# A change to a kernel

A Trainium2 kernel in Tile. Each change is traced through the code before it is run; then its result is given, and at the end why.

## The inputs

From the reference program:

~~~python
D_MODEL = 1024
BATCH = 1
SEQ = 256
DEPTH = 2
HEAD_DIM = 64
ROPE_THETA = 10000.0
RET_HEADS = 4
RET_DK = 64
RET_DV = 64
RET_CHUNK = 128
SWA_Q_HEADS = 6
SWA_KV_HEADS = 2
SWA_WINDOW = 128
SWA_BLOCK = 128
MLA_HEADS = 6
MLA_Q_RANK = 384
MLA_KV_RANK = 256
MLA_NOPE = 64
MLA_ROPE = 32
MLA_V = 64
MLA_BLOCK = 128
RET_W = RET_HEADS * RET_DV
SWA_W = SWA_Q_HEADS * HEAD_DIM
MLA_W = MLA_HEADS * MLA_V
D_MIX = RET_W + SWA_W + MLA_W
IN_SIZES = (
    RET_HEADS * RET_DK,
    RET_HEADS * RET_DK,
    RET_W,
    RET_W,
    SWA_Q_HEADS * HEAD_DIM,
    SWA_KV_HEADS * HEAD_DIM,
    SWA_KV_HEADS * HEAD_DIM,
    MLA_Q_RANK,
    MLA_KV_RANK,
    MLA_ROPE,
)
IN_COLS = sum(IN_SIZES)
N_EXPERTS = 16
N_GROUPS = 4
EXPERTS_PER_GROUP = N_EXPERTS // N_GROUPS
TOP_K = 2
D_EXPERT = 256
DEEPNORM_ALPHA = (2 * DEPTH) ** 0.25
DEEPNORM_BETA = (8 * DEPTH) ** -0.25
LN_EPS = 1e-5
RMS_EPS = 1e-6
NEG_INF = -1e30
kernel_name = "hymba_style_ret_swa_mla_grouped_moe_deepnorm"
def setup_inputs(seed: int = 0) -> dict:
    key = jax.random.key(seed)
    ks = jax.random.split(key, 20)
    f32 = jnp.float32
    nrm = lambda k, shape, s: jax.random.normal(k, shape, f32) * s
    return {
        "x": nrm(ks[0], (BATCH, SEQ, D_MODEL), 1.0),
        "w_in": nrm(ks[1], (DEPTH, D_MODEL, IN_COLS), D_MODEL ** -0.5),
        "ret_gn_w": 1.0 + nrm(ks[2], (DEPTH, RET_W), 0.02),
        "swa_sinks": nrm(ks[3], (DEPTH, SWA_Q_HEADS), 0.5),
        "mla_q_norm_w": 1.0 + nrm(ks[4], (DEPTH, MLA_Q_RANK), 0.02),
        "mla_kv_norm_w": 1.0 + nrm(ks[5], (DEPTH, MLA_KV_RANK), 0.02),
        "mla_w_uq": nrm(ks[6], (DEPTH, MLA_Q_RANK, MLA_HEADS * (MLA_NOPE + MLA_ROPE)), MLA_Q_RANK ** -0.5),
        "mla_w_ukv": nrm(ks[7], (DEPTH, MLA_KV_RANK, MLA_HEADS * (MLA_NOPE + MLA_V)), MLA_KV_RANK ** -0.5),
        "w_out": nrm(ks[8], (DEPTH, D_MIX, D_MODEL), DEEPNORM_BETA * D_MIX ** -0.5),
        "ln1_g": 1.0 + nrm(ks[9], (DEPTH, D_MODEL), 0.02),
        "ln1_b": nrm(ks[10], (DEPTH, D_MODEL), 0.02),
        "router_w": nrm(ks[11], (D_MODEL, N_EXPERTS), D_MODEL ** -0.5),
        "router_bias": nrm(ks[12], (N_EXPERTS,), 0.01),
        "exp_w_gate_up": nrm(ks[13], (DEPTH, N_EXPERTS, D_MODEL, 2 * D_EXPERT), D_MODEL ** -0.5),
        "exp_w_down": nrm(ks[14], (DEPTH, N_EXPERTS, D_EXPERT, D_MODEL), DEEPNORM_BETA * D_EXPERT ** -0.5),
        "ln2_g": 1.0 + nrm(ks[15], (DEPTH, D_MODEL), 0.02),
        "ln2_b": nrm(ks[16], (DEPTH, D_MODEL), 0.02),
    }
def setup_inputs(seed=0):
    import zlib
    import numpy as np
    out = dict(_drawn_inputs(seed))
    spreads = {}
    factors = {'ret_gn_w': 8.0, 'swa_sinks': 8.0, 'mla_q_norm_w': 6.004, 'mla_kv_norm_w': 5.941}
    for name, (base, spread) in spreads.items():
        noise = np.random.default_rng([zlib.crc32(name.encode()), seed]).standard_normal(out[name].shape)
        drawn = base * np.exp(spread * noise) if base else spread * noise
        out[name] = __import__('jax').numpy.asarray(drawn.astype(out[name].dtype))
    for name, factor in factors.items():
        out[name] = (out[name] * factor).astype(out[name].dtype)
    return out
~~~

## The kernel

This version passes the check below.

~~~python
import math
from contextlib import ExitStack
import numpy as np
import concourse.bass as bass
import concourse.tile as tile
from concourse import mybir
from concourse._compat import with_exitstack
F32 = mybir.dt.float32
F32R = mybir.dt.float32r
BF = mybir.dt.bfloat16
I32 = mybir.dt.int32
AF = mybir.ActivationFunctionType
OP = mybir.AluOpType
AX = mybir.AxisListType
DEPTH, D, S, C = 2, 1024, 256, 2336
NE, F = 16, 256
ALPHA = (2 * DEPTH) ** 0.25
LN_EPS, RMS_EPS = 1e-5, 1e-6
NEG = -1e30
CAP = 32
BIG, PICK = 1e30, 2e30
MLA_SCALE = 96.0 ** -0.5
SWA_SCALE = 0.125
K_COSR, K_SINR, K_COSM, K_SINM = 0, 128, 256, 320
K_ID, K_CAUS, K_WIN, K_DEC, K_TRI, K_SLOT, K_RANK = 384, 512, 640, 896, 1920, 2048, 2080
K_N = 2112
def constants():
    f = np.float32
    out = np.zeros((128, K_N), f)
    def trig(d, oc, os):
        inv = f(10000.0) ** (-np.arange(0, d, 2, dtype=f) / f(d))
        for t in range(2):
            ang = (np.arange(128, dtype=f) + f(128 * t))[:, None] * inv.astype(f)[None, :]
            c, s = np.cos(ang).astype(f), np.sin(ang).astype(f)
            out[:, oc + t * d:oc + (t + 1) * d] = np.concatenate([c, c], 1)
            out[:, os + t * d:os + (t + 1) * d] = np.concatenate([-s, s], 1)
    trig(64, K_COSR, K_SINR)
    trig(32, K_COSM, K_SINM)
    i = np.arange(128)
    out[:, K_ID:K_ID + 128] = np.eye(128)
    out[:, K_CAUS:K_CAUS + 128] = np.where(i[None, :] <= i[:, None], 0, NEG)
    out[:, K_WIN:K_WIN + 128] = np.where(i[None, :] > i[:, None], 0, NEG)
    out[:, K_WIN + 128:K_WIN + 256] = out[:, K_CAUS:K_CAUS + 128]
    for h in range(4):
        lg = math.log(1.0 - 2.0 ** (-5.0 - h))
        rel = (i[None, :] - i[:, None]).astype(np.float64)
        o = K_DEC + 256 * h
        out[:, o:o + 128] = np.where(rel >= 0, np.exp(np.maximum(rel, 0) * lg), 0) * 0.125
        out[:, o + 128:o + 256] = np.exp((128 + rel) * lg) * 0.125
    out[:, K_TRI:K_TRI + 128] = (i[:, None] < i[None, :])
    out[:, K_SLOT:K_SLOT + 32] = np.arange(1, 33)
    out[:, K_RANK:K_RANK + 16] = BIG
    return out
class Arena:
    def __init__(self, n):
        self.segs = [[0, n, 0]]
        self.used = {}
        self.clock = 0
    def take(self, n, top=False):
        fit = [s for s in self.segs if s[1] >= n]
        if not fit:
            return None
        if top:
            s = max(fit, key=lambda s: s[0])
        else:
            low = [s for s in fit if s[0] < LOW]
            after = [s for s in low if s[0] >= self.clock]
            s = (after or low or fit)[0]
            self.clock = s[0] + n
        if top:
            off = s[0] + s[1] - n
        else:
            off = s[0]
            s[0] += n
        s[1] -= n
        if s[1] == 0:
            self.segs.remove(s)
        self.used[off] = n
        return off
    def give(self, off):
        n = self.used.pop(off)
        self.segs.append([off, n, 0])
        self.segs.sort()
        out = []
        for s in self.segs:
            if out and out[-1][0] + out[-1][1] == s[0]:
                out[-1][1] += s[1]
            else:
                out.append(s)
        self.segs = out
class Buf:
    def __init__(self, nc, base, arena, n, name, top=False):
        self.off = arena.take(n, top)
        assert self.off is not None, (name, n, arena.segs)
        self.nc, self.base, self.arena, self.n, self.name, self.t = nc, base, arena, n, name, {}
    def whole(self, dt):
        if dt not in self.t:
            w = 2 if dt == BF else 1
            h = self.nc.alloc_sbuf_tensor_at(self.name + {F32: "", F32R: "_r", BF: "_b"}[dt], [128, self.n * w], dt,
                                             offset=self.base + 4 * self.off)
            self.t[dt] = h.ap()
        return self.t[dt]
    @property
    def ap(self):
        return self.whole(F32)
    def v(self, a=0, b=None, *dims, r=False):
        p = self.whole(F32R if r else F32)[:, a:self.n if b is None else b]
        if len(dims) == 2:
            p = p.rearrange("p (a b) -> p a b", b=dims[1])
        elif len(dims) == 3:
            p = p.rearrange("p (a b c) -> p a b c", b=dims[1], c=dims[2])
        return p
    def part(self, a, b, dt):
        if (a, b, dt) not in self.t:
            h = self.nc.alloc_sbuf_tensor_at(f"{self.name}_{a}_{b}_{dt.name}", [128, b - a], dt,
                                             offset=self.base + 4 * (self.off + a))
            self.t[a, b, dt] = h.ap()
        return self.t[a, b, dt]
    def free(self):
        self.arena.give(self.off)
def f_(ap):
    return ap.bitcast(F32)
def dram(ap, off, dims):
    return bass.AP(tensor=ap.tensor, offset=ap.offset + off, ap=[list(d) for d in dims])
ARENA = 53200
UNIT = 4096
LOW = ARENA - 10 * UNIT
@with_exitstack
def hybrid_decoder_kernel(ctx: ExitStack, tc: tile.TileContext, x, w_in, ret_gn_w, swa_sinks,
                          mla_q_norm_w, mla_kv_norm_w, mla_w_uq, mla_w_ukv, w_out, ln1_g, ln1_b,
                          router_w, router_bias, exp_w_gate_up, exp_w_down, ln2_g, ln2_b, const, out,
                          probe=None):
    nc = tc.nc
    psum = ctx.enter_context(tc.tile_pool(name="ps", bufs=1, space=bass.MemoryType.PSUM))
    base = (nc.sbuf_base + 31) // 32 * 32
    nc.alloc_sbuf_tensor("slab", [128, ARENA], F32)
    P = psum.tile([128, 8, 512], F32, name="psum")
    arena = Arena(ARENA)
    nb = [0]
    def alloc(n, name, top=None):
        if top is None:
            top = n >= 4096
        nb[0] += 1
        return Buf(nc, base, arena, n, f"{name}_{nb[0]}", top)
    act, dve, pe, gp = nc.scalar, nc.vector, nc.tensor, nc.gpsimd
    def copy(e, o, i):
        if e is act:
            act.activation(o, i, AF.Copy)
        else:
            e.tensor_copy(o, i)
    hb = [None]
    Xb = alloc(2048, "x")
    X = Xb.v(0, None, 2, 1024)
    KB = alloc(K_N, "const")
    IDB = alloc(128, "ident")
    ident = IDB.ap
    nc.sync.dma_start(ident, const[:, K_ID:K_ID + 128])
    for t in range(2):
        nc.sync.dma_start(X[:, t], dram(x, 128 * t * D, [[D, 128], [1, D]]))
    def kc(o, n):
        return KB.v(o, o + n)
    def w_src(key):
        kind, l, i = key
        if kind == "in":
            c0, n = i
            return 8 * n, [(0, 8 * n, (8, n), dram(w_in, l * D * C + c0, [[C, 128], [128 * C, 8], [1, n]]))]
        if kind == "u":
            return 3264, [(0, 1728, (3, 576), dram(mla_w_uq, l * 384 * 576, [[576, 128], [128 * 576, 3], [1, 576]])),
                          (1728, 3264, (2, 768), dram(mla_w_ukv, l * 256 * 768, [[768, 128], [128 * 768, 2], [1, 768]]))]
        if kind == "out":
            return 4096, [(0, 4096, (4, 1024), dram(w_out, (l * D + 512 * i) * D, [[D, 128], [128 * D, 4], [1, D]]))]
        if kind == "gu":
            u, h = i
            o = (l * NE + 2 * u) * D * 2 * F + 512 * h * 2 * F
            return 4096, [(0, 4096, (2, 4, 512), dram(exp_w_gate_up, o, [[512, 128], [D * 512, 2], [128 * 512, 4], [1, 512]]))]
        o = (l * NE + 2 * i) * F * D
        return 4096, [(0, 4096, (2, 2, 1024), dram(exp_w_down, o, [[D, 128], [F * D, 2], [128 * D, 2], [1, D]]))]
    B3, B4, B2, B0, B1 = (1536, 512), (2048, 288), (1024, 512), (0, 512), (512, 512)
    stream = []
    for l in range(DEPTH):
        stream += [("in", l, B3), ("in", l, B4), ("u", l, 0), ("in", l, B2), ("in", l, B0), ("in", l, B1),
                   ("out", l, 0), ("out", l, 1)]
        for u in range(8):
            stream += [("gu", l, (u, 0)), ("gu", l, (u, 1)), ("dn", l, u)]
    stream.reverse()
    W = {}
    live = [0]
    limit = [2]
    def pump(n=None):
        if n is not None:
            limit[0] = n
        while stream and live[0] < limit[0] * UNIT:
            n, parts = w_src(stream[-1])
            key = stream.pop()
            b = alloc(UNIT, "w", True)
            live[0] += b.n
            for a, z, dims, src in parts:
                o = b.v(a, z, *dims)
                if key == ("in", 0, B3):
                    for k in range(0, 8, 2):
                        nc.sync.dma_start(o[:, k:k + 2], dram(src, 128 * C * k, [src.ap[0], [src.ap[1][0], 2], src.ap[2]]))
                elif len(dims) == 3:
                    for e in range(dims[0]):
                        nc.sync.dma_start(o[:, e], bass.AP(tensor=src.tensor, offset=src.offset + e * src.ap[1][0],
                                                           ap=[src.ap[0], src.ap[2], src.ap[3]]))
                else:
                    nc.sync.dma_start(o, src)
            W[key] = b
    def wfree(key):
        b = W.pop(key)
        live[0] -= b.n
        b.free()
        pump()
    W_need = lambda key: W[key]
    pump(2)
    nc.sync.dma_start(KB.ap, const)
    small = alloc(64, "small")
    rbias = small.v(0, 16)
    mhalf = small.v(16, 32)
    dve.memset(mhalf, -0.5)
    nc.scalar.dma_start(rbias, dram(router_bias, 0, [[0, 128], [1, NE]]))
    rwb = alloc(128, "router")
    rw = rwb.v(0, None, 8, 16)
    nc.scalar.dma_start(rw, dram(router_w, 0, [[NE, 128], [128 * NE, 8], [1, NE]]))
    par = alloc(64, "par")
    rows = alloc(1024, "rows")
    nrow = alloc(128, "nrow")
    gbA = alloc(2048, "gb")
    gnb = alloc(256, "gn")
    gnr = alloc(256, "gnr")
    hstep = [0]
    def hchunk(n):
        i = hstep[0] % 4
        hstep[0] += 1
        return hb[0].v(1024 * i, 1024 * i + n, r=True)
    trb = alloc(64, "tri")
    CM = alloc(256, "caus2")
    acc_i = [0]
    mis_i = [0]
    def acc():
        acc_i[0] += 1
        return (acc_i[0] - 1) % 4
    def mis():
        mis_i[0] += 1
        return 4 + (mis_i[0] - 1) % 4
    def transpose(o, i, n=128):
        pe.transpose(o, i, ident[:n, :n] if n != 128 else ident)
    def load_rows(l):
        for i, src in enumerate((ln1_g, ln1_b, ln2_g, ln2_b)):
            nc.scalar.dma_start(rows.ap[32 * i:32 * i + 1], dram(src, l * D, [[D, 1], [1, D]]))
        nc.scalar.dma_start(gnr.ap[0:1], dram(ret_gn_w, l * 256, [[256, 1], [1, 256]]))
    def norm_rows(i):
        for j in range(2):
            gp.partition_broadcast(gbA.v(1024 * j, 1024 * j + 1024), rows.ap[64 * i + 32 * j:64 * i + 32 * j + 1])
    st = alloc(384, "stats")
    st_i = [0]
    def stat(n):
        if st_i[0] + n > 384:
            st_i[0] = 0
        o = st_i[0]
        st_i[0] += n
        return st.v(o, o + n)
    def rstd(var, eps, n, scale=1.0):
        a, b = stat(n), stat(n)
        dve.tensor_scalar(a, var, scale, eps, op0=OP.mult, op1=OP.add)
        gp.tensor_tensor(b, a, mhalf[:, 0:n], op=OP.pow)
        return b
    lnst = alloc(24, "lnst").v(0, None, 2, 12)
    def ln_stats(t, j):
        dve.bn_stats(lnst[:, t, 6 * j:6 * j + 6], X[:, t, 512 * j:512 * j + 512])
    def layer_norm(t, gb):
        mv = stat(2)
        dve.bn_aggr(mv, lnst[:, t].rearrange("p (a b) -> p a b", b=6))
        rs = rstd(mv[:, 1:2], LN_EPS, 1)
        for j in range(2):
            z = X[:, t, 512 * j:512 * j + 512]
            dve.scalar_tensor_tensor(z, z, mv[:, 0:1], gb.v(512 * j, 512 * j + 512), op0=OP.subtract, op1=OP.mult)
            dve.scalar_tensor_tensor(z, z, rs, gb.v(1024 + 512 * j, 1536 + 512 * j), op0=OP.mult, op1=OP.add)
    def split_T(src_of, t, n_k, H, L, scale=None):
        tt = slice(128 * t, 128 * t + 128)
        for k0 in range(0, n_k, 4):
            m = min(4, n_k - k0)
            b = mis()
            for a in range(m):
                transpose(P[:, b, a * 128:a * 128 + 128], src_of(k0 + a))
            if scale is None:
                pv = P[:, b, :128 * m].rearrange("p (a b) -> p a b", b=128)
                act.activation(H[:, k0:k0 + m, tt], pv, AF.Copy)
                dve.tensor_sub(L[:, k0:k0 + m, tt], pv, f_(H[:, k0:k0 + m, tt]))
            else:
                for a in range(m):
                    pv = P[:, b, 128 * a:128 * a + 128]
                    sc = scale[:, k0 + a:k0 + a + 1]
                    act.activation(H[:, k0 + a, tt], pv, AF.Copy, scale=sc)
                    dve.scalar_tensor_tensor(L[:, k0 + a, tt], pv, sc, f_(H[:, k0 + a, tt]), op0=OP.mult, op1=OP.subtract)
    def split_w(b, o, n, h=None):
        h = hchunk(n) if h is None else h
        w, wl = b.v(o, o + n), b.part(o, o + n, F32R)
        act.activation(h, w, AF.Copy)
        dve.tensor_sub(wl, w, f_(h))
        return h, wl
    def mm3(o, xh, xl, wh, wl, first, last):
        pe.matmul(o, xh, wh, start=first, stop=False)
        pe.matmul(o, xh, wl, start=False, stop=False)
        pe.matmul(o, xl, wh, start=False, stop=last)
    def rope(o, i, cos, sin, nh, d):
        h = d // 2
        t2 = alloc(nh * d, "rope")
        tv = t2.v(0, None, nh, d)
        cb = cos[:, None, :].to_broadcast([128, nh, d])
        for s in range(2):
            dve.tensor_mul(tv[:, :, s * h:s * h + h], i[:, :, h - s * h:d - s * h],
                           sin[:, None, s * h:s * h + h].to_broadcast([128, nh, h]))
        dve.tensor_mul(o, i, cb)
        gp.tensor_tensor(o, o, tv, op=OP.add)
        t2.free()
    def mixers(l):
        hb[0] = alloc(4096, "h")
        XHL = alloc(4096, "xT")
        XH, XL = XHL.v(0, 2048, 8, 256, r=True), XHL.v(2048, 4096, 8, 256, r=True)
        for t in range(2):
            split_T(lambda k: X[:, t, 128 * k:128 * k + 128], t, 8, XH, XL)
        pump(5)
        gq, gkv, sink = par.v(0, 3), par.v(3, 5), par.v(8, 14)
        nc.scalar.dma_start(nrow.ap[0:3], dram(mla_q_norm_w, l * 384, [[128, 3], [1, 128]]))
        nc.scalar.dma_start(nrow.ap[3:5], dram(mla_kv_norm_w, l * 256, [[128, 2], [1, 128]]))
        b = mis()
        transpose(P[:, b, 0:5], nrow.ap[0:5], 5)
        copy(act, par.v(0, 5), P[:, b, 0:5])
        nc.scalar.dma_start(sink, dram(swa_sinks, l * 6, [[0, 128], [1, 6]]))
        sink8 = par.v(16, 22)
        gp.tensor_scalar(sink8, sink, 1.0 / SWA_SCALE, 1.0, op0=OP.mult, op1=OP.mult)
        load_rows(l)
        gp.partition_broadcast(gnb.ap, gnr.ap[0:1])
        norm_rows(0)
        def project(blk, evac):
            n = blk[1]
            b = W[("in", l, blk)]
            banks = [acc(), acc()]
            for k0 in range(0, 8, 2):
                h, lo = split_w(b, k0 * n, 2 * n)
                for k in (k0, k0 + 1):
                    wh, wl = (y[:, (k - k0) * n:(k - k0 + 1) * n] for y in (h, lo))
                    for t in range(2):
                        mm3(P[:, banks[t], :n], XH[:, k, 128 * t:128 * t + 128], XL[:, k, 128 * t:128 * t + 128],
                            wh, wl, k == 0, k == 7)
            for t in range(2):
                evac(t, P[:, banks[t], :n])
            wfree(("in", l, blk))
        def rms(t, p, n, dst):
            junk = alloc(n, "junk")
            ss = stat(1)
            act.activation(junk.ap, p, AF.Square, accum_out=ss)
            rs = rstd(ss, RMS_EPS, 1, 1.0 / n)
            act.activation(dst, p, AF.Copy, scale=rs)
            junk.free()
        SV = alloc(256, "sv")
        sv = SV.v(0, None, 2, 128)
        CQ = alloc(768, "cq")
        cq = CQ.v(0, None, 2, 384)
        CKV = alloc(512, "ckv")
        ckv = CKV.v(0, None, 2, 256)
        KPE = alloc(64, "kpe")
        kpe = KPE.v(0, None, 2, 32)
        def ev3(t, p):
            copy(dve, sv[:, t], p[:, 0:128])
            rms(t, p[:, 128:512], 384, cq[:, t])
        def ev4(t, p):
            rms(t, p[:, 0:256], 256, ckv[:, t])
            rope(kpe[:, t:t + 1], p[:, 256:288][:, None, :], kc(K_COSM + 32 * t, 32), kc(K_SINM + 32 * t, 32), 1, 32)
        project(B3, ev3)
        project(B4, ev4)
        CT = alloc(2560, "cT")
        cqH, cqL = CT.v(0, 768, 3, 256, r=True), CT.v(768, 1536, 3, 256, r=True)
        ckH, ckL = CT.v(1536, 2048, 2, 256, r=True), CT.v(2048, 2560, 2, 256, r=True)
        for t in range(2):
            split_T(lambda k: cq[:, t, 128 * k:128 * k + 128], t, 3, cqH, cqL, gq)
            split_T(lambda k: ckv[:, t, 128 * k:128 * k + 128], t, 2, ckH, ckL, gkv)
        CQ.free()
        CKV.free()
        SQK = alloc(1024, "sqk")
        sqk = SQK.v(0, None, 2, 512)
        project(B2, lambda t, p: copy(act if t else dve, sqk[:, t], p))
        wu = W[("u", l, 0)]
        Q = alloc(1152, "mq")
        q = Q.ap.rearrange("p (t h d) -> p t h d", t=2, h=6)
        K = alloc(1152, "mk")
        k_ = K.ap.rearrange("p (t h d) -> p t h d", t=2, h=6)
        V = alloc(768, "mv")
        v = V.ap.rearrange("p (t h d) -> p t h d", t=2, h=6)
        uqs = [split_w(wu, 576 * i, 576) for i in range(3)]
        for t in range(2):
            for hf in range(2):
                b = mis()
                for i in range(3):
                    mm3(P[:, b, :288], cqH[:, i, 128 * t:128 * t + 128], cqL[:, i, 128 * t:128 * t + 128],
                        uqs[i][0][:, 288 * hf:288 * hf + 288], uqs[i][1][:, 288 * hf:288 * hf + 288], i == 0, i == 2)
                pv = P[:, b, :288].rearrange("p (h d) -> p h d", d=96)
                act.activation(q[:, t, 3 * hf:3 * hf + 3, 0:64], pv[:, :, 0:64], AF.Copy)
                rope(q[:, t, 3 * hf:3 * hf + 3, 64:96], pv[:, :, 64:96], kc(K_COSM + 32 * t, 32),
                     kc(K_SINM + 32 * t, 32), 3, 32)
        uks = [split_w(wu, 1728 + 768 * i, 768) for i in range(2)]
        for t in range(2):
            for hf in range(2):
                b = mis()
                for i in range(2):
                    mm3(P[:, b, :384], ckH[:, i, 128 * t:128 * t + 128], ckL[:, i, 128 * t:128 * t + 128],
                        uks[i][0][:, 384 * hf:384 * hf + 384], uks[i][1][:, 384 * hf:384 * hf + 384], i == 0, i == 1)
                pv = P[:, b, :384].rearrange("p (h d) -> p h d", d=128)
                act.activation(k_[:, t, 3 * hf:3 * hf + 3, 0:64], pv[:, :, 0:64], AF.Copy)
                dve.tensor_copy(v[:, t, 3 * hf:3 * hf + 3, :], pv[:, :, 64:128])
            gp.tensor_copy(k_[:, t, :, 64:96], kpe[:, t][:, None, :].to_broadcast([128, 6, 32]))
        CT.free()
        wfree(("u", l, 0))
        KPE.free()
        QT = alloc(1536, "qT")
        qT = QT.v(0, None, 6, 256)
        KT = alloc(1536, "kT")
        kT = KT.v(0, None, 6, 256)
        for h0 in range(0, 6, 2):
            for src, dst, e in ((q, qT, act), (k_, kT, dve)):
                b = mis()
                for a in range(2):
                    for t in range(2):
                        transpose(P[:96, b, (2 * a + t) * 128:(2 * a + t + 1) * 128], src[:, t, h0 + a])
                copy(e, dst[:96, h0:h0 + 2], P[:96, b].rearrange("p (a b) -> p a b", b=256))
        Q.free()
        K.free()
        MIX = alloc(4096, "mixT")
        mH, mL = MIX.v(0, 2048, 8, 256, r=True), MIX.v(2048, 4096, 8, 256, r=True)
        def attend(kcix, s0, s1, banks, mask1, scale, vof, snk=None):
            sb = [alloc(384, "p0"), alloc(384, "p1")]
            pts = [alloc(384, "pt0"), alloc(384, "pt1")]
            mx, nb, sm, rc, es = (stat(4) for _ in range(5))
            part = ((0, 128), (128, 384))
            for u in range(2):
                init = -3.0e38 if snk is None else sink8[:, snk + u:snk + u + 1]
                for t, (a, z) in enumerate(part):
                    c = 2 * u + t
                    dve.tensor_tensor_reduce(out=sb[u].v(a, z), in0=(s0, s1)[t][u],
                                             in1=mask1 if t else kc(K_CAUS, 128), scale=1.0, scalar=init,
                                             op0=OP.add, op1=OP.max, accum_out=mx[:, c:c + 1])
                dve.tensor_scalar(nb[:, 2 * u:2 * u + 2], mx[:, 2 * u:2 * u + 2], -scale, None, op0=OP.mult)
                for t, (a, z) in enumerate(part):
                    c = 2 * u + t
                    act.activation(sb[u].v(a, z), sb[u].v(a, z), AF.Exp, bias=nb[:, c:c + 1], scale=scale,
                                   accum_out=sm[:, c:c + 1])
            if snk is not None:
                dve.tensor_tensor(es.rearrange("p (u t) -> p u t", t=2), nb.rearrange("p (u t) -> p u t", t=2),
                                  sink[:, snk:snk + 2][:, :, None].to_broadcast([128, 2, 2]), op=OP.add)
                act.activation(es, es, AF.Exp)
                dve.tensor_add(sm, sm, es)
            dve.reciprocal(rc, sm)
            for u in range(2):
                for t, (a, z) in enumerate(part):
                    dve.tensor_scalar(sb[u].v(a, z), sb[u].v(a, z), rc[:, 2 * u + t:2 * u + t + 1], None, op0=OP.mult)
                for i in range(3):
                    transpose(P[:, banks[u], 128 * i:128 * i + 128], sb[u].v(128 * i, 128 * i + 128))
                copy(act if u else dve, pts[u].ap, P[:, banks[u], :384])
            b = banks[0]
            for u in range(2):
                pe.matmul(P[64 * u:64 * u + 64, b, 0:256], vof(u, 0), pts[u].v(0, 256), start=True, stop=False,
                          skip_group_check=True)
            for u in range(2):
                pe.matmul(P[64 * u:64 * u + 64, b, 128:256], vof(u, 1), pts[u].v(256, 384), start=False, stop=True,
                          skip_group_check=True)
            act.activation(mH[:, kcix], P[:, b, 0:256], AF.Copy)
            dve.tensor_sub(mL[:, kcix], P[:, b, 0:256], f_(mH[:, kcix]))
            for x_ in sb + pts:
                x_.free()
        def latent(pr):
            banks = [mis(), mis()]
            for u in range(2):
                h, b = 2 * pr + u, banks[u]
                pe.matmul(P[:, b, 0:128], qT[:96, h, 0:128], kT[:96, h, 0:128], start=True, stop=True)
                pe.matmul(P[:, b, 128:384], qT[:96, h, 128:256], kT[:96, h, :], start=True, stop=True)
            attend(5 + pr, [P[:, b, 0:128] for b in banks], [P[:, b, 128:384] for b in banks], banks, CM.ap, MLA_SCALE,
                   lambda u, t: v[:, t, 2 * pr + u, :])
        def window(pr):
            banks = [mis(), mis()]
            kvs = [(2 * pr + u) // 3 for u in range(2)]
            for t in range(2):
                n = 128 * (t + 1)
                kk = kvv[:, 2 * kvs[0]:2 * kvs[0] + 2, 0:n] if kvs[0] == kvs[1] else kvv[:, 0:4:3, 0:n]
                pe.matmul(P[:, banks[t], 0:2 * n], sqT[:, pr, 128 * t:128 * t + 128], kk, start=True, stop=True)
            attend(2 + pr, [P[:, banks[0], 128 * u:128 * u + 128] for u in range(2)],
                   [P[:, banks[1], 256 * u:256 * u + 256] for u in range(2)], banks, kc(K_WIN, 256), SWA_SCALE,
                   lambda u, t: sv[:, t, 64 * kvs[u]:64 * kvs[u] + 64], 2 * pr)
        for pr in range(3):
            latent(pr)
        V.free()
        QT.free()
        KT.free()
        pump(6)
        RQK = alloc(1024, "rqk")
        rqk = RQK.v(0, None, 2, 512)
        def ev0(t, p):
            rope(rqk[:, t].rearrange("p (h d) -> p h d", d=64), p.rearrange("p (h d) -> p h d", d=64),
                 kc(K_COSR + 64 * t, 64), kc(K_SINR + 64 * t, 64), 8, 64)
        project(B0, ev0)
        SQT = alloc(768, "sqT")
        sqT = SQT.v(0, None, 3, 256)
        b = mis()
        for a in range(2):
            for t in range(2):
                transpose(P[:, b, (2 * a + t) * 128:(2 * a + t + 1) * 128], sqk[:, t, 128 * a:128 * a + 128])
        copy(act, sqT[:, 0:2], P[:, b].rearrange("p (a b) -> p a b", b=256))
        b = mis()
        for a in range(2):
            for t in range(2):
                transpose(P[:, b, (2 * a + t) * 128:(2 * a + t + 1) * 128], sqk[:, t, 256 + 128 * a:384 + 128 * a])
        copy(dve, sqT[:, 2], P[:, b, 0:256])
        kvar = alloc(1024, "kvar")
        gp.memset(kvar.ap, 0.0)
        kvv = kvar.v(0, None, 4, 256)
        for kv in range(2):
            for u in range(2):
                copy(act if u else dve, kvv[64 * u:64 * u + 64, 2 * kv + u], P[64 * kv:64 * kv + 64, b, 256:512])
        SQK.free()
        for pr in range(3):
            window(pr)
        kvar.free()
        SV.free()
        SQT.free()
        RV = alloc(512, "rv")
        rv = RV.v(0, None, 2, 256)
        RG = alloc(512, "rg")
        rg = RG.v(0, None, 2, 256)
        def ev1(t, p):
            copy(act, rv[:, t], p[:, 0:256])
            th = alloc(256, "tanh")
            act.activation(th.ap, p[:, 256:512], AF.Tanh, scale=0.5)
            dve.scalar_tensor_tensor(th.ap, th.ap, 1.0, p[:, 256:512], op0=OP.add, op1=OP.mult)
            dve.scalar_tensor_tensor(rg[:, t], th.ap, 0.5, gnb.ap, op0=OP.mult, op1=OP.mult)
            th.free()
        project(B1, ev1)
        XHL.free()
        RKT = alloc(512, "rkT")
        rkT = RKT.v(0, None, 2, 256)
        qvar = alloc(1024, "qvar")
        gp.memset(qvar.ap, 0.0)
        qvv = qvar.v(0, None, 2, 512)
        for pr in range(2):
            b = mis()
            for a, c0 in ((0, 128 * pr), (1, 256 + 128 * pr)):
                for t in range(2):
                    transpose(P[:, b, (2 * a + t) * 128:(2 * a + t + 1) * 128], rqk[:, t, c0:c0 + 128])
            copy(act, rkT[:, pr], P[:, b, 256:512])
            for u in range(2):
                copy(dve if u else act, qvv[64 * u:64 * u + 64, pr, 256 * u:256 * u + 256], P[64 * u:64 * u + 64, b, 0:256])
        RQK.free()
        RO = alloc(512, "ro")
        ro = RO.v(0, None, 2, 256)
        ATs = []
        for pr in range(2):
            AT = alloc(768, "AT")
            ATs.append(AT)
            b0, b1 = mis(), mis()
            pe.matmul(P[:, b0, :], rkT[:, pr, 0:128], qvv[:, pr], start=True, stop=True)
            pe.matmul(P[:, b1, 0:256], rkT[:, pr, 128:256],
                      qvv[:, pr].rearrange("p (u i) -> p u i", u=2)[:, :, 128:256], start=True, stop=True)
            dve.tensor_mul(AT.v(0, 512), P[:, b0, :], kc(K_DEC + 512 * pr, 512))
            dve.tensor_mul(AT.v(512, 768, 2, 128), P[:, b1, 0:256].rearrange("p (u i) -> p u i", u=2),
                           kc(K_DEC + 512 * pr, 512).rearrange("p (u i) -> p u i", u=2)[:, :, 0:128])
        for t in range(2):
            b = mis()
            for h in range(4):
                at0, at1 = ATs[h // 2].v(0, 512), ATs[h // 2].v(512, 768, 2, 128)
                u = h % 2
                o = P[:, b, 64 * h:64 * h + 64]
                pe.matmul(o, at0[:, 256 * u + 128 * t:256 * u + 128 * t + 128], rv[:, 0, 64 * h:64 * h + 64],
                          start=True, stop=t == 0)
                if t:
                    pe.matmul(o, at1[:, u], rv[:, 1, 64 * h:64 * h + 64], start=False, stop=True)
            mv = stat(8).rearrange("p (u a) -> p u a", a=2)
            for h in range(4):
                bs = stat(6)
                dve.bn_stats(bs, P[:, b, 64 * h:64 * h + 64])
                dve.bn_aggr(mv[:, h], bs)
            rs = rstd(mv[:, :, 1], LN_EPS, 4)
            o3, g3 = (y.rearrange("p (h d) -> p h d", d=64) for y in (ro[:, t], rg[:, t]))
            dve.tensor_tensor(o3, P[:, b, 0:256].rearrange("p (h d) -> p h d", d=64),
                              mv[:, :, 0:1].to_broadcast([128, 4, 64]), op=OP.subtract)
            gp.tensor_tensor(g3, g3, rs[:, :, None].to_broadcast([128, 4, 64]), op=OP.mult)
            dve.tensor_mul(ro[:, t], ro[:, t], rg[:, t])
            b = mis()
            for pr in range(2):
                transpose(P[:, b, 128 * pr:128 * pr + 128], ro[:, t, 128 * pr:128 * pr + 128])
            pv = P[:, b, 0:256].rearrange("p (a b) -> p a b", b=128)
            act.activation(mH[:, 0:2, 128 * t:128 * t + 128], pv, AF.Copy)
            dve.tensor_sub(mL[:, 0:2, 128 * t:128 * t + 128], pv, f_(mH[:, 0:2, 128 * t:128 * t + 128]))
        for x_ in ATs + [RV, RG, RKT, RO, qvar]:
            x_.free()
        R = Routing(l)
        order = (5, 6, 7, 2, 3, 4, 0, 1)
        for j in range(2):
            hs = {}
            for k in order:
                h = hb[0].v(512 * k, 512 * k + 512, r=True)
                hs[k] = split_w(W[("out", l, k // 4)], 1024 * (k % 4) + 512 * j, 512, h)
            for t in range(2):
                bk = 2 * t + j
                for k in order:
                    mm3(P[:, bk, :], mH[:, k, 128 * t:128 * t + 128], mL[:, k, 128 * t:128 * t + 128],
                        hs[k][0], hs[k][1], k == order[0], k == order[-1])
                z = X[:, t, 512 * j:512 * j + 512]
                dve.scalar_tensor_tensor(z, z, ALPHA, P[:, bk, :], op0=OP.mult, op1=OP.add)
                ln_stats(t, j)
                if j:
                    layer_norm(t, gbA)
                    R.route(t)
        pump(0)
        hb[0].free()
        wfree(("out", l, 0))
        wfree(("out", l, 1))
        MIX.free()
        return R
    def mask_init():
        gp.memset(CM.v(0, 128), 0.0)
        gp.tensor_copy(CM.v(128, 256), kc(K_CAUS, 128))
    mask_init()
    class Routing:
        def __init__(self, l):
            self.l = l
            arena.clock = 0
            self.SX = alloc(80, "route2")
            self.GT = alloc(1024, "gt")
            self.gt = self.GT.v(0, None, 2, 512, r=True)
            self.X1T = alloc(2048, "x1T")
            self.x1T = self.X1T.v(0, None, 8, 256)
            self.OHb = alloc(1024, "oh")
            self.oh = self.OHb.v(0, None, 2, 512, r=True)
            self.OHG = alloc(1024, "ohg")
            self.ohg = self.OHG.v(0, None, 2, 512)
            self.SM = alloc(640, "route")
            self.gex = self.SX.v(0, 32, 2, 16)
            self.qs = self.SX.v(32, 64)
            self.gs = self.SX.v(64, 72, 2, 4)
            self.gsp = self.SX.v(72, 80)
        def route(self, t):
            x1T, oh, ohg, gt = self.x1T, self.oh, self.ohg, self.gt
            tt = slice(128 * t, 128 * t + 128)
            m = self.SM.v(320 * t, 320 * t + 320)
            for g in range(2):
                b = mis()
                for a in range(4):
                    transpose(P[:, b, 128 * a:128 * a + 128], X[:, t, 128 * (4 * g + a):128 * (4 * g + a) + 128])
                copy(act if g else dve, x1T[:, 4 * g:4 * g + 4, tt], P[:, b].rearrange("p (a b) -> p a b", b=128))
            b = mis()
            for k in range(8):
                pe.matmul(P[:16, b, 0:128], rw[:, k], x1T[:, k, tt], start=k == 0, stop=k == 7)
            lt = m[:16, 0:128]
            copy(act, lt, P[:16, b, 0:128])
            b = mis()
            transpose(P[:, b, 0:16], lt, 16)
            sc, bi = m[:, 128:144], m[:, 144:160]
            act.activation(sc, P[:, b, 0:16], AF.Sigmoid)
            dve.tensor_add(bi, sc, rbias)
            b4 = bi.rearrange("p (g a) -> p g a", a=4)
            rev = bass.AP(tensor=b4.tensor, offset=b4.offset + 3, ap=[list(b4.ap[0]), [4, 4], [-1, 2]])
            pr6 = m[:, 160:184].rearrange("p (g a) -> p g a", a=6)
            dve.tensor_add(pr6[:, :, 0:2], b4[:, :, 0:2], b4[:, :, 2:4])
            dve.tensor_add(pr6[:, :, 2:4], b4[:, :, 0:4:2], b4[:, :, 1:4:2])
            dve.tensor_add(pr6[:, :, 4:6], b4[:, :, 0:2], rev)
            gv, mb = m[:, 184:196], m[:, 196:220]
            gp.tensor_copy(gv[:, 4:12], kc(K_RANK, 8))
            gp.tensor_copy(mb[:, 16:24], kc(K_RANK, 8))
            dve.tensor_reduce(gv[:, 0:4], pr6, axis=AX.X, op=OP.max)
            t8 = m[:, 220:228]
            dve.max(t8, gv[:, 0:11])
            dve.match_replace(gv[:, 0:11], t8, gv[:, 0:11], PICK)
            dve.tensor_scalar(gv[:, 0:4], gv[:, 0:4], PICK, -BIG, op0=OP.is_lt, op1=OP.mult)
            dve.tensor_tensor(mb[:, 0:16].rearrange("p (g a) -> p g a", a=4), b4,
                              gv[:, 0:4][:, :, None].to_broadcast([128, 4, 4]), op=OP.add)
            u8 = m[:, 228:236]
            dve.max(u8, mb[:, 0:22])
            dve.match_replace(mb[:, 0:22], u8, mb[:, 0:22], PICK)
            mk = self.SM.whole(BF)[:, 2 * (320 * t + 240):2 * (320 * t + 240) + 16]
            dve.tensor_scalar(mk, mb[:, 0:16], PICK, None, op0=OP.is_equal)
            b = mis()
            pe.matmul(P[:, b, 0:16], trib, mk, start=True, stop=True)
            q = self.qs[:, 16 * t:16 * t + 16]
            dve.scalar_tensor_tensor(q, P[:, b, 0:16], 1.0, mk, op0=OP.add, op1=OP.mult)
            dve.tensor_tensor(oh[:, t].rearrange("p (e s) -> p e s", s=CAP),
                              q[:, :, None].to_broadcast([128, 16, CAP]),
                              kc(K_SLOT, CAP)[:, None, :].to_broadcast([128, 16, CAP]), op=OP.is_equal)
            ssum = stat(1)
            gate = m[:, 256:272]
            dve.scalar_tensor_tensor(gate, sc, 1.0, mk, op0=OP.mult, op1=OP.mult, accum_out=ssum)
            dve.reciprocal(ssum, ssum)
            dve.tensor_scalar(gate, gate, ssum, None, op0=OP.mult)
            dve.scalar_tensor_tensor(self.gex[:, t], q, float(CAP), gate, op0=OP.is_gt, op1=OP.mult)
            gp.tensor_tensor(ohg[:, t].rearrange("p (e s) -> p e s", s=CAP),
                             f_(oh[:, t]).rearrange("p (e s) -> p e s", s=CAP),
                             gate[:, :, None].to_broadcast([128, 16, CAP]), op=OP.mult)
        def gather(self, t):
            act.activation(self.x1[0][:, t], X[:, t], AF.Copy)
            dve.tensor_sub(self.x1[1][:, t], X[:, t], f_(self.x1[0][:, t]))
            gp.tensor_scalar(X[:, t], X[:, t], ALPHA, 1.0, op0=OP.mult, op1=OP.mult)
            for k in range(8):
                b = every()
                for i in range(2):
                    pe.matmul(P[:, b, :], self.x1[i][:, t, 128 * k:128 * k + 128], self.oh[:, t], start=i == 0, stop=i == 1)
                copy(act if k % 2 else dve, self.xg[k // 4][:, k % 4, :, t, :], P[:, b].rearrange("p (e s) -> p e s", s=CAP))
    ev_i = [0]
    def every():
        ev_i[0] += 1
        return (ev_i[0] - 1) % 8
    def experts(R):
        l = R.l
        norm_rows(1)
        R.XHL = alloc(4096, "x1HL")
        R.x1 = [R.XHL.v(0, 2048, 2, 1024, r=True), R.XHL.v(2048, 4096, 2, 1024, r=True)]
        XG = [alloc(4096, "xg0"), alloc(4096, "xg1")]
        R.xg = [y.ap.rearrange("p (k e t s) -> p k e t s", k=4, e=16, t=2) for y in XG]
        xg, gt, ohg = R.xg, R.gt, R.ohg
        pump(6)
        qm, qmx = stat(1), stat(1)
        dve.tensor_reduce(qm, R.qs, axis=AX.X, op=OP.max)
        b = every()
        transpose(P[0:1, b, 0:128], qm)
        dve.tensor_reduce(qmx[0:1], P[0:1, b, 0:128], axis=AX.X, op=OP.max)
        qi = stat(1).bitcast(I32)
        dve.tensor_copy(qi[0:1], qmx[0:1])
        for t in range(2):
            R.gather(t)
        for t in range(2):
            b = every()
            for g in range(4):
                transpose(P[:, b, 128 * g:128 * g + 128], ohg[:, t, 128 * g:128 * g + 128])
            dve.tensor_reduce(R.gs[:, t], P[:, b].rearrange("p (g i) -> p g i", i=128), axis=AX.X, op=OP.add)
            dve.tensor_scalar(gt[:, t], P[:, b], 0.0, None, op0=OP.is_gt)
        for par_ in range(2):
            for ei in range(2):
                for t in range(2):
                    qd, so = 64 * ei + 32 * t, 32 * (2 * par_ + ei)
                    act.activation(R.gsp[qd:qd + 32, par_:8:2], R.gs[so:so + 32, t], AF.Copy, scale=0.5)
        R.XHL.free()
        R.SM.free()
        R.OHb.free()
        R.OHG.free()
        ovf = nc.values_load(qi[0:1, 0:1])
        with tc.If(ovf > CAP):
            overflow(l, R.x1T, R.gex)
        R.X1T.free()
        pump(7)
        for u in range(8):
            g, pb = u // 2, u % 2
            bk = 4 + u % 2
            for hf in range(2):
                w = W[("gu", l, (u, hf))].v(0, None, 2, 4, 512)
                for k in range(4):
                    for e in range(2):
                        pe.matmul(P[64 * e:64 * e + 64, bk, :], xg[hf][:, k, 2 * u + e].rearrange("p t s -> p (t s)"),
                                  w[:, e, k], start=hf == 0 and k == 0, stop=hf == 1 and k == 3, skip_group_check=True)
                wfree(("gu", l, (u, hf)))
            TH = alloc(256, "th")
            dst = alloc(256, "a")
            act.activation(TH.ap, P[:, bk, 0:256], AF.Tanh, scale=0.5)
            dve.scalar_tensor_tensor(TH.ap, TH.ap, 1.0, P[:, bk, 0:256], op0=OP.add, op1=OP.mult)
            dve.scalar_tensor_tensor(dst.ap, TH.ap, R.gsp[:, u:u + 1], P[:, bk, 256:512], op0=OP.mult, op1=OP.mult)
            TH.free()
            for f in range(2):
                transpose(P[:, bk, 128 * f:128 * f + 128], dst.v(128 * f, 128 * f + 128))
            dst.free()
            AT = alloc(256, "aT")
            copy(act, AT.ap, P[:, bk, 0:256])
            w = W[("dn", l, u)].v(0, None, 2, 2, 1024)
            if pb == 0:
                YE = alloc(4096, "ye")
                yH, yL = YE.v(0, 2048, 2, 1024, r=True), YE.v(2048, 4096, 2, 1024, r=True)
            for j in range(2):
                for f in range(2):
                    for e in range(2):
                        pe.matmul(P[64 * e:64 * e + 64, 6 + j, :], AT.v(128 * f + 64 * e, 128 * f + 64 * e + 64),
                                  w[:, e, f, 512 * j:512 * j + 512], start=f == 0, stop=f == 1, skip_group_check=True)
                for t in range(2):
                    for ei in range(2):
                        so, qd = 64 * ei + 32 * t, 32 * (2 * pb + ei)
                        pv = P[so:so + 32, 6 + j, :]
                        jj = slice(512 * j, 512 * j + 512)
                        act.activation(yH[qd:qd + 32, t, jj], pv, AF.Copy)
                        dve.tensor_sub(yL[qd:qd + 32, t, jj], pv, f_(yH[qd:qd + 32, t, jj]))
            wfree(("dn", l, u))
            AT.free()
            if pb == 1:
                for t in range(2):
                    for j in range(2):
                        for i, y in enumerate((yH, yL)):
                            pe.matmul(P[:, 2 * t + j, :], gt[:, t, 128 * g:128 * g + 128],
                                      y[:, t, 512 * j:512 * j + 512], start=g == 0 and i == 0,
                                      stop=g == 3 and i == 1, skip_group_check=True)
                YE.free()
        for t in range(2):
            for j in range(2):
                z = X[:, t, 512 * j:512 * j + 512]
                dve.tensor_add(z, z, P[:, 2 * t + j, :])
                ln_stats(t, j)
            layer_norm(t, gbA)
        for bf in (R.GT, R.SX, *XG):
            bf.free()
        acc_i[0] = 0
    def overflow(l, x1T, gex):
        wt = [alloc(512, "ow0"), alloc(512, "ow1")]
        wd = alloc(1024, "owd")
        th, a_, at = alloc(256, "oth"), alloc(256, "oa"), alloc(256, "oat")
        for e in range(NE):
            for t in range(2):
                for k in range(8):
                    w = wt[k % 2].ap
                    nc.sync.dma_start(w, dram(exp_w_gate_up, ((l * NE + e) * D + 128 * k) * 512, [[512, 128], [1, 512]]))
                    pe.matmul(P[:, 4, :], x1T[:, k, 128 * t:128 * t + 128], w, start=k == 0, stop=k == 7)
                act.activation(th.ap, P[:, 4, 0:256], AF.Tanh, scale=0.5)
                dve.scalar_tensor_tensor(th.ap, th.ap, 1.0, P[:, 4, 0:256], op0=OP.add, op1=OP.mult)
                dve.scalar_tensor_tensor(a_.ap, th.ap, 0.5, P[:, 4, 256:512], op0=OP.mult, op1=OP.mult)
                dve.tensor_scalar(a_.ap, a_.ap, gex[:, t, e:e + 1], None, op0=OP.mult)
                for f in range(2):
                    transpose(P[:, 5, 128 * f:128 * f + 128], a_.v(128 * f, 128 * f + 128))
                copy(act, at.ap, P[:, 5, 0:256])
                for f in range(2):
                    nc.sync.dma_start(wd.ap, dram(exp_w_down, ((l * NE + e) * F + 128 * f) * D, [[D, 128], [1, D]]))
                    for j in range(2):
                        pe.matmul(P[:, 6 + j, :], at.v(128 * f, 128 * f + 128), wd.v(512 * j, 512 * j + 512),
                                  start=f == 0, stop=f == 1)
                for j in range(2):
                    z = X[:, t, 512 * j:512 * j + 512]
                    dve.tensor_add(z, z, P[:, 6 + j, :])
        for b in wt + [wd, th, a_, at]:
            b.free()
    trib = trb.whole(BF)
    dve.tensor_copy(trib, kc(K_TRI, 128))
    for l in range(DEPTH):
        R = mixers(l)
        if probe is not None and probe(tc, nc, l, "mix", X, out):
            return
        experts(R)
        if probe is not None and probe(tc, nc, l, "moe", X, out):
            return
    for t in range(2):
        nc.sync.dma_start(dram(out, 128 * t * D, [[D, 128], [1, D]]), X[:, t])
_INS = ["x", "w_in", "ret_gn_w", "swa_sinks", "mla_q_norm_w", "mla_kv_norm_w", "mla_w_uq", "mla_w_ukv", "w_out",
        "ln1_g", "ln1_b", "router_w", "router_bias", "exp_w_gate_up", "exp_w_down", "ln2_g", "ln2_b"]
def kernel(**inputs):
    import concourse.bacc as _bacc
    from concourse.bass_utils import run_bass_kernel_spmd as _run
    nc = _bacc.Bacc("TRN2", target_bir_lowering=False, num_devices=1)
    arrays, args = {}, []
    for name in _INS:
        a = np.ascontiguousarray(inputs[name])
        arrays[f"in_{name}_dram"] = a
        args.append(nc.dram_tensor(f"in_{name}_dram", a.shape, mybir.dt.from_np(a.dtype), kind="ExternalInput").ap())
    arrays["in_const_dram"] = constants()
    args.append(nc.dram_tensor("in_const_dram", (128, K_N), F32, kind="ExternalInput").ap())
    o = nc.dram_tensor("out_0_dram", (1, S, D), F32, kind="ExternalOutput").ap()
    with tile.TileContext(nc) as tc:
        hybrid_decoder_kernel(tc, *args, o)
    r = _run(nc, [arrays], core_ids=[0])
    return r.results[0]["out_0_dram"]
~~~

## The check

Each version is built for the chip and then run in the instruction-level simulator with its race detector on. The run must end, and the outputs must be finite and agree with the reference within bounds. A version can fail by a data race, a semaphore race, a deadlock, NaN or inf, wrong values, a read of memory that it has not written, or a refusal by the build. The simulator fills memory that was never written with NaN and refuses most reads of bytes that still belong to an earlier tile. Tile gives a tile its slot at its first write; tiles of one tag take their slots in the order in which the code first writes them, while other ready work may be reordered; a deadlock over slots is found when the kernel is built.

## Change 1, to the kernel above

~~~diff
--- before.py
+++ after.py
@@ -163,19 +163,26 @@
         kind, l, i = key
         if kind == "in":
             c0, n = i
-            return 8 * n, [(0, 8 * n, (8, n), dram(w_in, l * D * C + c0, [[C, 128], [128 * C, 8], [1, n]]))]
+            return [(2 * n * c, 2 * n * c + 2 * n, (2, n),
+                     dram(w_in, (l * D + 256 * c) * C + c0, [[C, 128], [128 * C, 2], [1, n]])) for c in range(4)]
         if kind == "u":
-            return 3264, [(0, 1728, (3, 576), dram(mla_w_uq, l * 384 * 576, [[576, 128], [128 * 576, 3], [1, 576]])),
-                          (1728, 3264, (2, 768), dram(mla_w_ukv, l * 256 * 768, [[768, 128], [128 * 768, 2], [1, 768]]))]
+            return ([(576 * c, 576 * c + 576, (1, 576), dram(mla_w_uq, (l * 384 + 128 * c) * 576, [[576, 128], [0, 1], [1, 576]]))
+                     for c in range(3)] +
+                    [(1728 + 768 * c, 2496 + 768 * c, (1, 768),
+                      dram(mla_w_ukv, (l * 256 + 128 * c) * 768, [[768, 128], [0, 1], [1, 768]])) for c in range(2)])
         if kind == "out":
-            return 4096, [(0, 4096, (4, 1024), dram(w_out, (l * D + 512 * i) * D, [[D, 128], [128 * D, 4], [1, D]]))]
+            return [(1024 * c, 1024 * c + 1024, (2, 512),
+                     dram(w_out, (l * D + 256 * c) * D + 512 * i, [[D, 128], [128 * D, 2], [1, 512]])) for c in OUT_ORDER]
         if kind == "gu":
             u, h = i
             o = (l * NE + 2 * u) * D * 2 * F + 512 * h * 2 * F
-            return 4096, [(0, 4096, (2, 4, 512), dram(exp_w_gate_up, o, [[512, 128], [D * 512, 2], [128 * 512, 4], [1, 512]]))]
+            return [(2048 * e, 2048 * e + 2048, (4, 512), dram(exp_w_gate_up, o + e * D * 512, [[512, 128], [128 * 512, 4], [1, 512]]))
+                    for e in range(2)]
         o = (l * NE + 2 * i) * F * D
-        return 4096, [(0, 4096, (2, 2, 1024), dram(exp_w_down, o, [[D, 128], [F * D, 2], [128 * D, 2], [1, D]]))]
+        return [(2048 * e, 2048 * e + 2048, (2, 1024), dram(exp_w_down, o + e * F * D, [[D, 128], [128 * D, 2], [1, D]]))
+                for e in range(2)]
     B3, B4, B2, B0, B1 = (1536, 512), (2048, 288), (1024, 512), (0, 512), (512, 512)
+    OUT_ORDER = (3, 2, 1, 0)
     stream = []
     for l in range(DEPTH):
         stream += [("in", l, B3), ("in", l, B4), ("u", l, 0), ("in", l, B2), ("in", l, B0), ("in", l, B1),
@@ -190,21 +197,12 @@
         if n is not None:
             limit[0] = n
         while stream and live[0] < limit[0] * UNIT:
-            n, parts = w_src(stream[-1])
             key = stream.pop()
             b = alloc(UNIT, "w", True)
             live[0] += b.n
-            for a, z, dims, src in parts:
-                o = b.v(a, z, *dims)
-                if key == ("in", 0, B3):
-                    for k in range(0, 8, 2):
-                        nc.sync.dma_start(o[:, k:k + 2], dram(src, 128 * C * k, [src.ap[0], [src.ap[1][0], 2], src.ap[2]]))
-                elif len(dims) == 3:
-                    for e in range(dims[0]):
-                        nc.sync.dma_start(o[:, e], bass.AP(tensor=src.tensor, offset=src.offset + e * src.ap[1][0],
-                                                           ap=[src.ap[0], src.ap[2], src.ap[3]]))
-                else:
-                    nc.sync.dma_start(o, src)
+            for a, z, dims, src in w_src(key):
+                o = b.part(a, z, F32).rearrange("p (a b) -> p a b", b=dims[1])
+                nc.sync.dma_start(o, src)
             W[key] = b
     def wfree(key):
         b = W.pop(key)
@@ -295,7 +293,7 @@
                     dve.scalar_tensor_tensor(L[:, k0 + a, tt], pv, sc, f_(H[:, k0 + a, tt]), op0=OP.mult, op1=OP.subtract)
     def split_w(b, o, n, h=None):
         h = hchunk(n) if h is None else h
-        w, wl = b.v(o, o + n), b.part(o, o + n, F32R)
+        w, wl = b.part(o, o + n, F32), b.part(o, o + n, F32R)
         act.activation(h, w, AF.Copy)
         dve.tensor_sub(wl, w, f_(h))
         return h, wl
@@ -592,12 +590,13 @@
         for x_ in ATs + [RV, RG, RKT, RO, qvar]:
             x_.free()
         R = Routing(l)
-        order = (5, 6, 7, 2, 3, 4, 0, 1)
+        order = (6, 7, 5, 4, 2, 3, 0, 1)
         for j in range(2):
             hs = {}
+            wo = W[("out", l, j)]
             for k in order:
                 h = hb[0].v(512 * k, 512 * k + 512, r=True)
-                hs[k] = split_w(W[("out", l, k // 4)], 1024 * (k % 4) + 512 * j, 512, h)
+                hs[k] = split_w(wo, 512 * k, 512, h)
             for t in range(2):
                 bk = 2 * t + j
                 for k in order:
@@ -609,9 +608,10 @@
                 if j:
                     layer_norm(t, gbA)
                     R.route(t)
+            if j == 0:
+                wfree(("out", l, 0))
         pump(0)
         hb[0].free()
-        wfree(("out", l, 0))
         wfree(("out", l, 1))
         MIX.free()
         return R
@@ -748,11 +748,12 @@
             g, pb = u // 2, u % 2
             bk = 4 + u % 2
             for hf in range(2):
-                w = W[("gu", l, (u, hf))].v(0, None, 2, 4, 512)
+                wb = W[("gu", l, (u, hf))]
+                w = [wb.part(2048 * e, 2048 * e + 2048, F32).rearrange("p (k c) -> p k c", c=512) for e in range(2)]
                 for k in range(4):
                     for e in range(2):
                         pe.matmul(P[64 * e:64 * e + 64, bk, :], xg[hf][:, k, 2 * u + e].rearrange("p t s -> p (t s)"),
-                                  w[:, e, k], start=hf == 0 and k == 0, stop=hf == 1 and k == 3, skip_group_check=True)
+                                  w[e][:, k], start=hf == 0 and k == 0, stop=hf == 1 and k == 3, skip_group_check=True)
                 wfree(("gu", l, (u, hf)))
             TH = alloc(256, "th")
             dst = alloc(256, "a")
@@ -765,7 +766,8 @@
             dst.free()
             AT = alloc(256, "aT")
             copy(act, AT.ap, P[:, bk, 0:256])
-            w = W[("dn", l, u)].v(0, None, 2, 2, 1024)
+            wb = W[("dn", l, u)]
+            w = [wb.part(2048 * e, 2048 * e + 2048, F32).rearrange("p (k c) -> p k c", c=1024) for e in range(2)]
             if pb == 0:
                 YE = alloc(4096, "ye")
                 yH, yL = YE.v(0, 2048, 2, 1024, r=True), YE.v(2048, 4096, 2, 1024, r=True)
@@ -773,7 +775,7 @@
                 for f in range(2):
                     for e in range(2):
                         pe.matmul(P[64 * e:64 * e + 64, 6 + j, :], AT.v(128 * f + 64 * e, 128 * f + 64 * e + 64),
-                                  w[:, e, f, 512 * j:512 * j + 512], start=f == 0, stop=f == 1, skip_group_check=True)
+                                  w[e][:, f, 512 * j:512 * j + 512], start=f == 0, stop=f == 1, skip_group_check=True)
                 for t in range(2):
                     for ei in range(2):
                         so, qd = 64 * ei + 32 * t, 32 * (2 * pb + ei)
~~~

### Trace

1. Hunks in order.
- `w_src` "in": four parts `(2nc, 2nc+2n)` of `w_in`, dims `(2, n)`.
- "u": three 576-column and two 768-column parts, source with a `[0, 1]` dim.
- "out": buffer `i` becomes a column half, four 1024-column parts in `OUT_ORDER`.
- "gu", "dn": two 2048-column parts, one per expert.
- `OUT_ORDER = (3, 2, 1, 0)` added.
- `pump`: DMAs write `b.part(a, z, F32)` instead of `b.v(...)`; special cases removed.
- `split_w`: `w` read through `b.part(o, o + n, F32)`.
- Out projection: new `order`, `split_w(wo, 512 * k, 512, h)` on `W[("out", l, j)]`.
- `wfree(("out", l, 0))` moves to the end of `j == 0`.
- Experts: `w[e]` through `wb.part(2048 * e, 2048 * e + 2048, F32)` for gate-up and down.

2. Names. `part` caches on `(a, b, dt)` and otherwise creates a tensor `f"{self.name}_{a}_{b}_{dt.name}"` at `base + 4 * (off + a)`. Two different ranges therefore give two different tensors over shared bytes. Before the change the DMA wrote `whole(F32)` and `split_w` read `w` from `whole(F32)`: one name for writer and first reader. Now each first read must be matched against the range its DMA used. `OUT_ORDER` is bound before the first `pump(2)`, so the closure resolves.

3. "in" values and names. Old source row of chunk k: `128k + p`, column `c0 + col`, at SBUF `k*n`. New part c, a in 0..1: row `256c + 128a + p`, SBUF `2nc + an`, so k = 2c + a; same data. `project` calls `split_w(b, k0 * n, 2 * n)` for k0 = 0, 2, 4, 6. With n = 512: (0,1024), (1024,2048), (2048,3072), (3072,4096), equal to the DMA parts. With n = 288: (0,576) … (1728,2304), again `2nc` with c = k0/2. Writer and reader hit the same cached tensor.

4. "u". DMA parts (0,576), (576,1152), (1152,1728), (1728,2496), (2496,3264). Readers: `split_w(wu, 576 * i, 576)` and `split_w(wu, 1728 + 768 * i, 768)` give exactly these five. Source rows `l*384 + 128c + p` and `l*256 + 128c + p` reproduce the old middle dim. The `[0, 1]` dim has count 1, names each element once and has shape [128,1,576], as does the rearranged destination; last dim contiguous, no cast, so legal on the sync queue.

5. "gu" and "dn". Offsets `o + e * D * 512` and `o + e * F * D` are the old per-`e` step `src.ap[1][0]`. Reader ranges (0,2048), (2048,4096) in F32 equal the writer ranges. `w[e][:, k]` is [128,512]; `w[e][:, f, 512j:512j+512]` is [128,512]. Banks, `start` and `stop` are untouched. These reads close on the cache key.

6. "out" values. Buffer i, part c, a: row `256c + 128a + p`, columns `512i … 512i+511`, SBUF `1024c + 512a`. With k = 2c + a that is `512k`, the offset that `split_w(wo, 512 * k, 512, h)` uses, and `wo` for j holds column half j, matching `P[:, 2t + j]` and `X[:, t, 512j:…]`. `order` is a permutation of 0..7; `start` at k = 6, `stop` at k = 1. `h = hb[0].v(512k, 512k+512)` spans 0..4096. The arithmetic of addresses is right.

7. "out" names. Who writes the bytes under the name that is read? The DMAs write (3072,4096), (2048,3072), (1024,2048), (0,1024). Layer 0, j = 0, first trip k = 6: `b.part(3072, 3584, F32)` is not in the cache, so a new tensor `…_3072_3584_…` is made, and `act.activation(h, w, AF.Copy)` reads it at once. k = 7 reads (3584,4096), middle k = 4 reads (2048,2560), last k = 1 reads (512,1024). None of the eight ranges equals a DMA range. No instruction writes any of these eight F32 tensors; the bytes were last written under the 1024-wide name.

8. Does aliasing by address rescue step 7? The passing code does alias: `wl = part(F32R)` is written over bytes of `whole(F32)`, and arena space is reused under new names. In each of those cases the first access under a new name is a write: `dve.tensor_sub(wl, w, …)` writes `wl` before `mm3` reads it, and fresh buffers are written by DMA, copy, memset or another compute instruction before they are read. That shows write ordering across aliases is handled for this kernel, but gives no case of a read under a name never written. Step 7 is the first such case among the weight paths. The check states that the simulator refuses most reads of bytes that still belong to an earlier tile; these bytes belong to the DMA's tensor. The code of `alloc_sbuf_tensor_at` is not printed, and the Trainium skill does not say how the simulator tracks names.

9. If the refusal did not come, is the read ordered after the DMA? The DMA is issued on the sync queue in a `pump` reached from `wfree` of B0 or B1 or `pump(6)`. Only its completion semaphore says that data landed, as the Trainium skill's page DMA: Bandwidth & Descriptors states. A wait on that semaphore exists only if the dependency is drawn across the two names. With address-based tracking the read is ordered; with name-based tracking it is a race. This is a possible second fault, on the same instruction.

10. Early `wfree(("out", l, 0))`. It follows the j = 0 matmuls in program order and triggers `pump()` with limit 6. Live count after `pump(6)`: B0, B1, out0, out1, gu(0,0), gu(0,1); the frees of B0 and B1 add dn(0), gu(1,0). Freeing out0 loads gu(1,1) into a top 4096 segment; one was just returned, so `take` finds a fit. Entering `experts`, five units are live instead of four, but `pump(6)` fills to six in both versions. Space at that point: six weights plus XHL, XG0, XG1 is nine units against ten above `LOW`, less the 2,584 columns that the routing buffers still take there, so nine whole units are left. In layer 0 the new DMA overwrites bytes last read as `wl` by the j = 0 matmuls, in layer 1 the bytes of the freed `XHL`, last read by `project(B1)`; both are a write-after-read, of the kind that `wfree` in `project` already creates, and j = 1 reads only `W[("out", l, 1)]`, so no stale reader remains.

11. Removed blocks. The B3 special case and the 3-dim loop carried no explicit waits; their DMA splitting is now done by the parts. Extra sync-queue DMAs wait on earlier accesses of their bytes and on earlier DMAs, so no cycle forms.

12. Weighing. "in", "u", "gu" and "dn" close on equal cache keys; space and the moved free close. The out projection reads 512-wide F32 tensors that nothing wrote under their names, on every schedule, first at layer 0, j = 0, k = 6. A refused read of bytes owned by another tensor ranks first; a race report on the same read ranks second; a pass needs purely address-based ownership. The forecast is a refused read.

Verdict before the run: it reads memory that it has not written, or goes out of bounds (chance of passing: 36 in 100).

### Result

The version read memory that it had not written, or went out of bounds.

~~~text
RuntimeError: Attempt to read data for sbuf tensor w_34_1024_1536_float32_1081 (id: 163) accessed memory that's potentially conflicting with
  - w_34_1024_2048_float32_334 (line 115, id: 69)
~~~

## Trying a fix

Step 7 found it. `w_34` is ("out", 0, 0); the refused read is k = 2, columns 1024 to 1536, inside the DMA's tensor 1024 to 2048, not the predicted first k = 6. The reader must slice the DMA's tensor, which keeps the four transfers.

~~~diff
--- before.py
+++ after.py
@@ -292,7 +292,8 @@
                     act.activation(H[:, k0 + a, tt], pv, AF.Copy, scale=sc)
                     dve.scalar_tensor_tensor(L[:, k0 + a, tt], pv, sc, f_(H[:, k0 + a, tt]), op0=OP.mult, op1=OP.subtract)
-    def split_w(b, o, n, h=None):
+    def split_w(b, o, n, h=None, w=None):
         h = hchunk(n) if h is None else h
-        w, wl = b.part(o, o + n, F32), b.part(o, o + n, F32R)
+        w = b.part(o, o + n, F32) if w is None else w
+        wl = b.part(o, o + n, F32R)
         act.activation(h, w, AF.Copy)
         dve.tensor_sub(wl, w, f_(h))
@@ -597,5 +598,6 @@
             for k in order:
                 h = hb[0].v(512 * k, 512 * k + 512, r=True)
-                hs[k] = split_w(wo, 512 * k, 512, h)
+                w2 = wo.part(1024 * (k // 2), 1024 * (k // 2) + 1024, F32)
+                hs[k] = split_w(wo, 512 * k, 512, h, w2[:, 512 * (k % 2):512 * (k % 2) + 512])
             for t in range(2):
                 bk = 2 * t + j
~~~

All eight reads now use the four cached tensors that the DMAs wrote, at column 512k. Each `wl` still overwrites only its own half after that half is read, as the original kernel did inside `whole(F32)`. No allocation is added. The remaining risk is a fault hidden behind this one, chiefly the early release of ("out", l, 0); its one freed unit covers the one unit `pump` takes, so a pass is likely. Chance of passing: 87 in 100.

The patched version passed the check.

The pass confirms that slicing the DMA's 1024-wide tensors cures the refused read; the patched version was not run on a chip. The patch keeps the change's transfers. "The reader must slice the DMA's tensor" is too strong: eight 512-wide parts in the "out" branch of `w_src`, matching the readers' keys, should also mend it (not run), with eight transfers instead of four. The early release of ("out", l, 0) passed together with the patch.

## Why change 1 failed

The rule comes from the check and the message: most reads are refused where their bytes belong to another tensor, even at the right address. In the earlier kernel the DMA and `w = b.v(o, o + n)` shared `whole(F32)`. Harm on a chip depends on whether the wait for the DMA is drawn across the two names (not run). If that wait is missing, the patch supplies it, since the DMA and the reader then share one tensor; if it is drawn, the patch only changes the tensor through which the same bytes are read.

The trace in hindsight. Step 7 decided it: no 512-wide range equals a DMA range. Step 12's "first at layer 0, j = 0, k = 6" is false for the refused read: layer and j hold, but k is 2. Likely `project(B1)`, starting at `hstep` 21 on chunk 1, released the `hb` columns of k = 2 first; the schedule is not printed.

Step 9's "`wfree` of B0 or B1 or `pump(6)`" is false: in layer 0, out0 is loaded at `wfree` of B4 and out1 at `wfree` of B2. The patched version has no cross-name read like the one step 9 weighs.

Step 8 left open how names are tracked; the message shows that the simulator tells tensors apart even where they share an address.

To carry over. When a change moves DMA destinations onto sub-tensors cached by `(a, b, dt)` over shared SBUF bytes, list every reader's range and confirm that each read goes through the tensor that last wrote its bytes, whole or sliced; correct addresses alone do not pass.
